# A change to a kernel

A Trainium2 kernel in Tile. Each change is traced through the code before it is run; then its result is given, and at the end why.

## The inputs

From the reference program:

~~~python
D_MODEL = 1024
BATCH = 1
SEQ = 2048
DEPTH = 1
CHUNK = 64
MIX_WIDTH = D_MODEL
POOL_WIDTH = MIX_WIDTH // 2
POOL_WINDOWS = (2, 4, 8, 16)
POOL_GROUPS = len(POOL_WINDOWS)
POOL_GROUP_DIM = POOL_WIDTH // POOL_GROUPS
DN_WIDTH = MIX_WIDTH - POOL_WIDTH
DN_HEADS = 4
DN_HEAD_DIM = DN_WIDTH // DN_HEADS
CONV_K = 4
IN_COLS = POOL_WIDTH + 4 * DN_WIDTH + 2 * DN_HEADS
MEM_LEN = 256
XA_HEADS = 4
XA_HEAD_DIM = D_MODEL // XA_HEADS
D_FF = 4 * D_MODEL
EPS = 1e-6
kernel_name = "hymba_pool_gdn_memxattn_layer"
_drawn_inputs = setup_inputs
def setup_inputs(seed: int = 0) -> dict:
    key = jax.random.key(seed)
    ks = jax.random.split(key, 24)
    def nrm(k, shape, scale):
        return jax.random.normal(k, shape, jnp.float32) * scale
    def gain(k, shape):
        return 1.0 + 0.05 * jax.random.normal(k, shape, jnp.float32)
    L = DEPTH
    return {
        "x": nrm(ks[0], (BATCH, SEQ, D_MODEL), 1.0),
        "mem": nrm(ks[1], (BATCH, MEM_LEN, D_MODEL), 1.0),
        "norm_mix_g": gain(ks[2], (L, D_MODEL)),
        "w_in": nrm(ks[3], (L, D_MODEL, IN_COLS), D_MODEL ** -0.5),
        "w_pool": nrm(ks[4], (L, POOL_GROUPS, POOL_GROUP_DIM, POOL_GROUP_DIM), POOL_GROUP_DIM ** -0.5),
        "pool_scale": gain(ks[5], (L, POOL_WIDTH)),
        "conv_w": nrm(ks[6], (L, CONV_K, 3 * DN_WIDTH), CONV_K ** -0.5),
        "a_log": jnp.log(jax.random.uniform(ks[7], (L, DN_HEADS), jnp.float32, 1.0, 16.0)),
        "dt_bias": 0.5 + 0.1 * jax.random.normal(ks[8], (L, DN_HEADS), jnp.float32),
        "dn_out_norm_g": gain(ks[9], (L, DN_HEAD_DIM)),
        "w_out": nrm(ks[10], (L, MIX_WIDTH, D_MODEL), MIX_WIDTH ** -0.5),
        "norm_xattn_g": gain(ks[11], (L, D_MODEL)),
        "mem_norm_g": gain(ks[12], (L, D_MODEL)),
        "w_xq": nrm(ks[13], (L, D_MODEL, D_MODEL), D_MODEL ** -0.5),
        "w_xk": nrm(ks[14], (L, D_MODEL, D_MODEL), D_MODEL ** -0.5),
        "w_xv": nrm(ks[15], (L, D_MODEL, D_MODEL), D_MODEL ** -0.5),
        "w_xo": nrm(ks[16], (L, D_MODEL, D_MODEL), D_MODEL ** -0.5),
        "norm_mlp_g": gain(ks[17], (L, D_MODEL)),
        "w_up": nrm(ks[18], (L, D_MODEL, D_FF), D_MODEL ** -0.5),
        "w_down": nrm(ks[19], (L, D_FF, D_MODEL), D_FF ** -0.5),
        "final_norm_g": gain(ks[20], (D_MODEL,)),
    }
def setup_inputs(seed=0):
    import zlib
    import numpy as np
    out = dict(_drawn_inputs(seed))
    spreads = {}
    factors = {'dt_bias': 8.0,
     'dn_out_norm_g': 3.243,
     'norm_xattn_g': 8.0,
     'mem_norm_g': 8.0,
     'norm_mlp_g': 6.526}
    for name, (base, spread) in spreads.items():
        noise = np.random.default_rng([zlib.crc32(name.encode()), seed]).standard_normal(out[name].shape)
        drawn = base * np.exp(spread * noise) if base else spread * noise
        out[name] = __import__('jax').numpy.asarray(drawn.astype(out[name].dtype))
    for name, factor in factors.items():
        out[name] = (out[name] * factor).astype(out[name].dtype)
    return out
~~~

## The kernel

This version passes the check below. Parts that the changes do not touch are left out, as marked.

~~~python
from contextlib import ExitStack
import concourse.bass as bass
import concourse.tile as tile
from concourse import bass_utils, mybir
from concourse.masks import make_identity
from concourse._compat import with_exitstack
F32 = mybir.dt.float32
F32R = mybir.dt.float32r
BF16 = mybir.dt.bfloat16
AF = mybir.ActivationFunctionType
ALU = mybir.AluOpType
P = 128
# ... lines 13 to 17 left out
TB = 512
NB = S // TB
NT = TB // P
# ... lines 21 to 27 left out
def hymba_layer(ctx: ExitStack, tc: tile.TileContext, x, mem, norm_mix_g, w_in, w_pool, pool_scale, conv_w,
                a_log, dt_bias, dn_out_norm_g, w_out, norm_xattn_g, mem_norm_g, w_xq, w_xk, w_xv, w_xo,
                norm_mlp_g, w_up, w_down, final_norm_g, out):
# ... lines 31 to 35 left out
    wp = ctx.enter_context(tc.tile_pool(name="wp", bufs=3))
    sm = ctx.enter_context(tc.tile_pool(name="sm", bufs=2))
# ... lines 38 to 40 left out
    ps_dl = ctx.enter_context(tc.tile_pool(name="ps_dl", bufs=2, space=bass.MemoryType.PSUM))
    yT_d = [dram.tile([D, TB], F32, tag=f"yT_d{i}", name=f"yT_d{i}") for i in range(NB)]
    wop_d = dram.tile([TB, D], F32, tag="wop_d", name="wop_d")
# ... lines 44 to 47 left out
    NS = NB // 2
# ... lines 49 to 58 left out
        return ps_tr.tile([P, 512], F32, tag="tr", name=nm)
    def dl_tile(nm):
        return ps_dl.tile([P, 512], F32, tag="dl", name=nm)
# ... lines 62 to 68 left out
        raw = wp.tile([P, SW], F32, tag="w32", name=f"ws_{nm}")[:, :a * n]
        nc.sync.dma_start(raw.rearrange("p (a n) -> p a n", a=a), src)
        hi = wp.tile([P, SW], F32R, tag="whi", name=f"wh_{nm}")[:, :a * n]
        lo = wp.tile([P, SW], F32R, tag="wlo", name=f"wl_{nm}")[:, :a * n]
        split_ps(hi, lo, raw)
        return hi.rearrange("p (a n) -> p a n", a=a), lo.rearrange("p (a n) -> p a n", a=a)
    def split_ps(hi, lo, ps, gain=None):
        if gain is None:
            nc.scalar.copy(hi, ps)
            nc.vector.tensor_tensor(lo, ps, hi.bitcast(F32), ALU.subtract)
        else:
            nc.scalar.activation(hi, ps, AF.Copy, scale=gain)
            nc.vector.scalar_tensor_tensor(lo, ps, gain, hi.bitcast(F32), ALU.mult, ALU.subtract)
# ... lines 82 to 85 left out
    def powmh(dst, src, add):
        nc.scalar.activation(dst, src, AF.Copy, bias=add)
        nc.gpsimd.tensor_tensor(dst, dst, mhalf[:, :dst.shape[-1]], ALU.pow)
    def rms_scale(dst, src, nm):
        ss = sm.tile([P, 1], F32, tag="ss", name=f"ss_{nm}", bufs=4)
        nc.scalar.activation(dst, src, AF.Square, scale=1.0 / 32, accum_out=ss)
        rs = sm.tile([P, 1], F32, tag="rs", name=f"rs_{nm}", bufs=4)
        powmh(rs, ss, EPS)
        return rs
    w_in_v = w_in.rearrange("(k p) c -> p k c", p=P)
    hctx = ctx.enter_context(ExitStack())
    hp = hctx.enter_context(tc.tile_pool(name="hp", bufs=8, side="right"))
    rctx = ctx.enter_context(ExitStack())
    xp = rctx.enter_context(tc.tile_pool(name="xp", bufs=4, side="right"))
    cvp = rctx.enter_context(tc.tile_pool(name="cvp", bufs=2, side="right"))
    def quad(w, kh, nh):
        return w[kh * TB:(kh + 1) * TB, nh * TB:(nh + 1) * TB]
# ... lines 103 to 107 left out
    def y_half(key, kh):
        if key == "o":
            return wop_d if kh == 0 else w_out[TB:D, :]
        return y_mat(key)[kh * TB:(kh + 1) * TB, :]
    def y_quad(key, kh, nh):
        return y_half(key, kh)[:, nh * TB:(nh + 1) * TB]
    def sums(key, alloc, eng):
        W = TB // 2
        src = [y_half(key, kh).rearrange("(c p) (a n) -> c p a n", p=P, a=2) for kh in range(2)]
        units = [(c, h) for c in range(4) for h in range(2)]
        def fetch(u):
            c, h = units[u]
            t_ = alloc(f"cb_{key}_{u}")
# ... lines 121 to 125 left out
        for u, (c, h) in enumerate(units):
# ... lines 127 to 129 left out
            c0 = c % 2 * TB + h * W
# ... lines 131 to 140 left out
    with ExitStack() as actx:
        dp = actx.enter_context(tc.tile_pool(name="dp", bufs=1))
        d2 = actx.enter_context(tc.tile_pool(name="d2", bufs=2))
        sma = actx.enter_context(tc.tile_pool(name="sma", bufs=2))
        def transposed_operand(src_tiles, ntok, gain, nm):
            res = []
            per = 512 // ntok
            for d0 in range(0, KC, per):
                hi = hp.tile([P, 512], F32R, tag="hhi", name=f"hhi_{nm}_{d0}")
                lo = hp.tile([P, 512], F32R, tag="hlo", name=f"hlo_{nm}_{d0}")
                for dd in range(per):
                    d = d0 + dd
                    pt = tr_tile(f"ptr_{nm}_{d}")
                    for t, st in enumerate(src_tiles):
# ... lines 155 to 157 left out
                    res.append((hi[:, sl], lo[:, sl]))
            return res
        threads = []
        def step():
            for th in list(threads):
                try:
                    next(th)
# ... lines 165 to 172 left out
        class Blk:
            pass
        def x_load(b):
            bk = Blk()
            bk.xts = []
            for t in range(NT):
                xt = xp.tile([P, D], F32, tag="xt", name=f"xt_{b}_{t}")
                nc.sync.dma_start(xt, x[b * TB + t * P:b * TB + (t + 1) * P, :])
                jk = d2.tile([P, D], BF16, tag="jk", name=f"jk_{b}_{t}", bufs=1)
                rs = rms_scale(jk, xt, f"x{b}_{t}")
                nc.vector.tensor_scalar_mul(xt, xt, rs)
                bk.xts.append(xt)
# ... lines 185 to 224 left out
        def load_consts():
# ... lines 226 to 231 left out
            nc.sync.dma_start(dtb, dt_bias.partition_broadcast(P))
            nc.sync.dma_start(nega, a_log.partition_broadcast(P))
# ... lines 234 to 236 left out
            nc.scalar.activation(nega, nega, AF.Exp)
            nc.vector.tensor_scalar_mul(nega, nega, -1.0)
        def proj_tm(b, bk, c0, n, done):
# ... lines 240 to 243 left out
            for t in range(NT):
# ... lines 245 to 249 left out
                done(t, ps)
                yield
        def proj_cm(b, bk, c0, done):
            for cc in range(0, 512, 256):
                ws = [wsplit(w_in_v[:, 4 * i:4 * i + 4, c0 + cc:c0 + cc + 256], 4, 256, f"in{b}_{c0 + cc}_{i}")
                      for i in range(2)]
                for c in range(2):
# ... lines 257 to 263 left out
                    done(cc // P + c, ps)
                    yield
        def gates(b, bk):
# ... lines 267 to 270 left out
            nc.vector.scalar_tensor_tensor(ab, ba, -1.0, ba, ALU.mult, ALU.max)
            nc.scalar.activation(ab, ab, AF.Exp, scale=-1.0)
            mnb = sma.tile([P, NT, H], F32, tag="mnb", name=f"mnb_{b}")
            nc.vector.tensor_scalar_min(mnb, bb, 0.0)
            nc.scalar.activation(mnb, mnb, AF.Exp)
            den = sma.tile([P, NT, H], F32, tag="den", name=f"den_{b}")
            nc.vector.tensor_scalar_add(den, ab[:, :, 0:4], 1.0)
            nc.vector.reciprocal(den, den)
            beta = sma.tile([P, NT, H], F32, tag="beta", name=f"beta_{b}")
            nc.vector.tensor_tensor(beta, mnb, den, ALU.mult)
            nc.scalar.activation(ab, ab, AF.Ln, bias=1.0)
            gg = sma.tile([P, NT, H], F32, tag="gg", name=f"gg_{b}")
            nc.vector.scalar_tensor_tensor(gg, aa, 0.0, ab[:, :, 4:8], ALU.max, ALU.add)
            nc.vector.tensor_tensor(gg, gg, nega.unsqueeze(1).broadcast_to([P, NT, H]), ALU.mult)
# ... lines 285 to 290 left out
            def masked(t):
                res = []
                for i, tag in enumerate(("gm", "hx")):
                    m_ = d2.tile([P, H, P], F32R, tag=tag, name=f"gm{i}_{b}_{t}")
                    nc.gpsimd.tensor_tensor(m_, inc4, gs[i].bitcast(F32)[:, t, :].unsqueeze(2).broadcast_to([P, H, P]),
                                            ALU.mult)
                    res.append(m_)
# ... lines 298 to 306 left out
            nc.scalar.activation(dec.rearrange("p a t h -> p (a t h)"), pg[:, :48], AF.Exp)
# ... lines 308 to 311 left out
            nc.vector.tensor_tensor(bk.kds, tail, beta, ALU.mult)
            bk.gates = True
            for t in range(NT):
# ... lines 315 to 317 left out
                if t + 2 < NT:
                    ms_.append(masked(t + 2))
                for h in range(H):
                    nc.scalar.activation(at[t][:, h, :], pd[:, h * P:(h + 1) * P], AF.Exp, bias=lnb[:, t, h:h + 1])
                nc.gpsimd.tensor_tensor(at[t], at[t], inc4, ALU.mult)
                yield
            bk.decay = True
        def conv_silu(b, ps, ch, dst):
# ... lines 326 to 333 left out
            for j in range(1, 4):
                nc.vector.scalar_tensor_tensor(a5, raw[:, j:j + 512], g_cv[:, j, ch:ch + 1], a5, ALU.mult, ALU.add)
# ... lines 336 to 341 left out
        def sumsq(pt, nm):
            ss = sma.tile([P, NT], F32, tag="sq4", name=f"sq4_{nm}", bufs=6)
            for t in range(NT):
                jk = d2.tile([P, P], BF16, tag="jq", name=f"jq_{nm}_{t}")
                nc.scalar.activation(jk, pt[:, t * P:(t + 1) * P], AF.Square, accum_out=ss[:, t:t + 1])
            return ss
        def k_head(b, bk, h, ps):
# ... lines 349 to 356 left out
            nc.vector.tensor_tensor(kd[:, h], pt.rearrange("p (t c) -> p t c", t=NT),
                                    rk.unsqueeze(2).broadcast_to([P, NT, P]), ALU.mult)
# ... lines 359 to 364 left out
            while not hasattr(bk, "gates"):
                yield
            nc.gpsimd.tensor_tensor(kd[:, h], kd[:, h], bk.kds[:, :, h:h + 1].broadcast_to([P, NT, P]), ALU.mult)
        def q_head(b, bk, h, ps):
# ... lines 369 to 372 left out
            nc.gpsimd.tensor_scalar(bk.sq[:, :, h], ss, float(P), float(P) * EPS, ALU.mult, ALU.add)
# ... lines 374 to 381 left out
        def inverse(b, bk):
            while bk.nk < H or not hasattr(bk, "decay"):
# ... lines 384 to 386 left out
            for t in range(NT):
# ... lines 388 to 391 left out
                nc.vector.tensor_tensor(UT[:, 4 * t:4 * t + 4, :], pu.rearrange("p (h c) -> p h c", h=H), bk.at[t],
                                        ALU.mult)
# ... lines 394 to 403 left out
            with tc.high_priority():
                for i in range(31, 0, -1):
                    w = 32 - i
                    tv = tb[:, :i * w].rearrange("p (r c) -> p r c", r=i)
                    nc.vector.tensor_tensor(tv, ub[:, 0:i, i:i + 1].broadcast_to([64, i, w]),
                                            xb[:, i:i + 1, i:32].broadcast_to([64, i, w]), ALU.mult)
# ... lines 410 to 416 left out
            threads.append(horner(b, bk, (0, 2)))
            threads.append(horner(b, bk, (1, 3)))
        def horner(b, bk, ts):
            UT = bk.UT
            for t in ts:
# ... lines 422 to 428 left out
                pv = dl_tile(f"pvt_{b}_{t}")
                for h in range(H):
                    nc.tensor.matmul(pv[:, h * P:(h + 1) * P], lhsT=UT[:, 4 * t + h, :], rhs=dT[:, h, :],
                                     start=True, stop=True)
                vT = d2.tile([P, H, P], F32, tag="vT", name=f"vT_{b}_{t}")
                nc.vector.tensor_tensor(vT, pv.rearrange("p (h c) -> p h c", h=H),
                                        offm.unsqueeze(1).broadcast_to([P, H, P]), ALU.mult)
# ... lines 436 to 450 left out
        def qk(b, bk):
            while bk.nq < H or bk.nk < H or not hasattr(bk, "UT"):
                yield
            nc.gpsimd.tensor_tensor(bk.sq, bk.sq, mhalf.rearrange("p (t h) -> p t h", t=NT), ALU.pow)
            for t in range(NT):
# ... lines 456 to 459 left out
                nc.vector.tensor_tensor(bk.at[t], pq.rearrange("p (h c) -> p h c", h=H), bk.at[t], ALU.mult)
                yield
            bk.qk = True
        def chain(b, bk):
            while not (hasattr(bk, "qk") and bk.nv == H):
                yield
            vv, kT, qT, kd, at, UT = bk.vv, bk.kT, bk.qT, bk.kd, bk.at, bk.UT
            for t in range(NT):
                while t not in bk.T:
# ... lines 469 to 471 left out
                if not fst:
# ... lines 473 to 476 left out
                    for h in range(H):
                        nc.vector.scalar_tensor_tensor(vv[:, h, t, :], p1[:, h * P:(h + 1) * P],
                                                       bk.ngam[:, t, h:h + 1], vv[:, h, t, :], ALU.mult, ALU.add)
# ... lines 480 to 484 left out
                    nc.vector.tensor_tensor(oq, p2.rearrange("p (h c) -> p h c", h=H),
                                            bk.gam[:, t, :].unsqueeze(2).broadcast_to([P, H, P]), ALU.mult)
# ... lines 487 to 494 left out
                if not (b == NB - 1 and t == NT - 1):
# ... lines 496 to 501 left out
                    else:
                        for h in range(H):
                            nc.vector.scalar_tensor_tensor(Sst[:, h, :], Sst[:, h, :], bk.tot[:, t, h:h + 1],
                                                           p5[:, h * P:(h + 1) * P], ALU.mult, ALU.add)
# ... lines 506 to 514 left out
                threads.append(y_tile(b, bk, t))
                yield
        def y_tile(b, bk, t):
            vv, sq, zt = bk.vv, bk.sq, bk.zt
            ov = vv[:, :, t, :]
            ms = sma.tile([P, H], F32, tag="ms", name=f"ms_{b}_{t}", bufs=4)
            for h in range(H):
                jk = d2.tile([P, P], BF16, tag="jq", name=f"jo_{b}_{t}_{h}")
                nc.scalar.activation(jk, vv[:, h, t, :], AF.Square, accum_out=ms[:, h:h + 1])
            s2 = sma.tile([P, H], F32, tag="s2", name=f"s2_{b}_{t}", bufs=4)
            nc.gpsimd.tensor_tensor(s2, sq[:, t, :], sq[:, t, :], ALU.mult)
            nc.gpsimd.tensor_tensor(s2, s2, ms, ALU.mult)
            nc.gpsimd.tensor_scalar(s2, s2, 1.0 / P, EPS, ALU.mult, ALU.add)
            nc.gpsimd.tensor_tensor(s2, s2, mhalf[:, :H], ALU.pow)
            nc.gpsimd.tensor_tensor(s2, s2, sq[:, t, :], ALU.mult)
            while bk.nz < NT:
                yield
            nc.gpsimd.tensor_tensor(zt[t], zt[t], s2.unsqueeze(2).broadcast_to([P, H, P]), ALU.mult)
            nc.vector.tensor_tensor(zt[t], zt[t], ov, ALU.mult)
# ... lines 534 to 539 left out
            nc.scalar.activation(yst, py.rearrange("p (h c) -> p h c", h=H), AF.Copy, scale=g_dn)
            nc.scalar.dma_start(yT_d[b][TB:D, t * P:(t + 1) * P].rearrange("(h p) s -> p h s", p=P), yst)
        def pool_group(b, g, ps):
# ... lines 543 to 549 left out
            while sh < w:
# ... lines 551 to 555 left out
            nc.vector.scalar_tensor_tensor(po[:, 0:512], cur[:, 15:527], 1.0 / w, raw[:, 15:527],
                                           ALU.mult, ALU.subtract)
            if b == 0:
                nc.vector.tensor_tensor(po[:, 0:w], cur[:, 15:15 + w], invc[:, 0:w], ALU.mult)
# ... lines 560 to 565 left out
        def w_pool_out():
            def transposed(g):
# ... lines 568 to 572 left out
                nc.scalar.activation(wpT, pwt[:, :P], AF.Copy, scale=g_psc[:, g:g + 1])
# ... lines 574 to 576 left out
            for g in range(4):
# ... lines 578 to 580 left out
                for hf in range(2):
                    wo = ht(f"wo_{g}_{hf}")
                    nc.sync.dma_start(wo, w_out[g * P:(g + 1) * P, hf * 512:(hf + 1) * 512])
                    wn = ht(f"wn_{g}_{hf}")
                    pw = acc_tile(f"pw_{g}_{hf}")
                    nc.tensor.matmul(pw, lhsT=wpT, rhs=wo, start=True, stop=True)
                    nc.scalar.copy(wn, pw)
                    nc.scalar.dma_start(wop_d[g * P:(g + 1) * P, hf * 512:(hf + 1) * 512], wn)
                yield
        def mem_proj(wsrc, dst, nm):
            mts = []
            for t in range(2):
                ss = sma.tile([P, 2], F32, tag="ss2", name=f"ss2_{nm}_{t}")
                halves = []
                for i in range(2):
# ... lines 596 to 598 left out
                    nc.scalar.activation(jk, mt, AF.Square, scale=1.0 / 32, accum_out=ss[:, i:i + 1])
                    halves.append(mt)
                rs = sma.tile([P, 1], F32, tag="rs", name=f"rsm_{nm}_{t}", bufs=4)
                nc.gpsimd.tensor_tensor(rs, ss[:, 0:1], ss[:, 1:2], ALU.add)
                powmh(rs, rs, EPS)
                for mt in halves:
                    nc.vector.tensor_scalar_mul(mt, mt, rs)
                mts.append(halves)
            yield
            mT = []
            for d0 in range(0, KC, 2):
                hi = hp.tile([P, 512], F32R, tag="hhi", name=f"mhi_{nm}_{d0}")
                lo = hp.tile([P, 512], F32R, tag="hlo", name=f"mlo_{nm}_{d0}")
                for dd in range(2):
# ... lines 613 to 619 left out
                    mT.append((hi[:, sl], lo[:, sl]))
# ... lines 621 to 635 left out
        def mem_load(src, nm):
            sv = src.rearrange("(k p) m -> p k m", p=P)
            res = []
            for i in range(4):
                raw = ht(f"{nm}st_{i}")
                nc.sync.dma_start(raw.rearrange("p (k m) -> p k m", k=2), sv[:, 2 * i:2 * i + 2, :])
# ... lines 642 to 646 left out
        def mem_qk():
# ... lines 648 to 650 left out
            def prep(h):
                qs = []
                for i in range(4):
                    q_ = ht(f"wq_{h}_{i}").rearrange("p (k e) -> p k e", k=2)
                    nc.sync.dma_start(q_, wq_v[:, 2 * i:2 * i + 2, h * 256:(h + 1) * 256])
                    qs.append(q_)
                wqT = []
                for e in range(2):
                    hi = wp.tile([P, SW], F32R, tag="whi", name=f"wqh_{h}_{e}")
                    lo = wp.tile([P, SW], F32R, tag="wlo", name=f"wql_{h}_{e}")
# ... lines 661 to 666 left out
                    wqT.append((hi, lo))
# ... lines 668 to 684 left out
        def mem_vo():
            vTm = mem_load(vTm_d, "lv")
            for h in range(H):
                ws = [wsplit(w_xo[(2 * h + e) * P:(2 * h + e + 1) * P, :].unsqueeze(1), 1, D, f"xo_{h}_{e}")
                      for e in range(2)]
                for mc in range(2):
                    for hf in range(2):
                        og = ht(f"ov_{h}_{mc}_{hf}")
                        ps = acc_tile(f"pvo_{h}_{mc}_{hf}")
                        for e in range(2):
                            vh, vl = vTm[2 * h + e]
                            mm3(ps, vh[:, mc * P:(mc + 1) * P], vl[:, mc * P:(mc + 1) * P],
# ... lines 697 to 699 left out
                        nc.scalar.dma_start(vwo_d[(2 * h + mc) * P:(2 * h + mc + 1) * P, hf * 512:(hf + 1) * 512], og)
                    yield
        def beside(main, side):
            for _ in main:
                next(side, None)
                yield
            for _ in side:
                yield
        def sums_out():
            for c in range(4):
                ys = [ht(f"so_{c}_{i}") for i in range(4)]
                for i, y_ in enumerate(ys):
# ... lines 712 to 717 left out
                for i, y_ in enumerate(ys):
                    nc.gpsimd.dma_start(sums_d["o"][i, c // 2, :, c % 2 * TB:(c % 2 + 1) * TB], y_)
                yield
        for b in range(NB):
# ... lines 722 to 724 left out
            bk.hn = transposed_operand(bk.xts, TB, g_mix, f"x{b}")
# ... lines 726 to 736 left out
            threads.append(gates(b, bk))
            bk.kT = dp.tile([P, H, TB], F32, tag="kT", name=f"kT_{b}")
            bk.kd = dp.tile([P, H, NT, P], F32, tag="kd", name=f"kd_{b}")
            dense(proj_cm(b, bk, C_K, lambda h, ps: threads.append(k_head(b, bk, h, ps))))
            threads.append(inverse(b, bk))
            bk.qT = dp.tile([P, H, TB], F32, tag="qT", name=f"qT_{b}")
            bk.sq = sma.tile([P, NT, H], F32, tag="sq", name=f"sq_{b}")
            dense(proj_cm(b, bk, C_Q, lambda h, ps: threads.append(q_head(b, bk, h, ps))))
            threads.append(qk(b, bk))
            bk.vv = dp.tile([P, H, NT, P], F32, tag="vv", name=f"vv_{b}")
            dense(proj_cm(b, bk, C_V, lambda h, ps: threads.append(v_head(b, bk, h, ps))))
            threads.append(chain(b, bk))
# ... lines 749 to 759 left out
            else:
                while any(th.gi_code.co_name.endswith("_head") for th in threads):
                    step()
                rctx.close()
                winT = rctx.enter_context(tc.tile_pool(name="winT", bufs=2, side="right", reuse_waits="tile"))
        first = {}
        def prep_first():
            for nm in ("sh", "sl", "th", "tl"):
                first[nm] = [winT.tile([P, D], F32R, tag=nm, name=f"{nm}_f{i}") for i in range(2)]
            for c in range(4):
                for src, hi, lo in ((yT_d[0], "sh", "sl"), (wop_d, "th", "tl")):
                    raw = ht(f"rf_{hi}_{c}")
                    nc.sync.dma_start(raw, src[c * P:(c + 1) * P, 0:TB])
                    sl = slice(c % 2 * TB, (c % 2 + 1) * TB)
# ... lines 774 to 778 left out
        for _ in mem_vo():
            step()
        for _ in range(4):
            next(pf)
            step()
        while threads:
            step()
    hpl = ctx.enter_context(tc.tile_pool(name="hpl", bufs=8, reuse_waits="tile"))
    ap_ = ctx.enter_context(tc.tile_pool(name="ap", bufs=10, reuse_waits="tile"))
    wx = ctx.enter_context(tc.tile_pool(name="wx", bufs=2, reuse_waits="tile"))
    tr = ctx.enter_context(tc.tile_pool(name="tr", bufs=3, reuse_waits="tile"))
    prp = ctx.enter_context(tc.tile_pool(name="prp", bufs=5, reuse_waits="tile"))
    jp = ctx.enter_context(tc.tile_pool(name="jp", bufs=1, reuse_waits="tile"))
    ORDER = (1, 2, 6, 7, 5, 4, 3)
    macros = [(kind, sb, 0) for kind in "osv" for sb in range(NS)]
    macros += [(kind, sb, g) for sb in range(NS) for g in range(DFF // D) for kind in "ud"]
    steps = [(mc, j) for mc in macros for j in ORDER]
    mac = {mc: {} for mc in macros}
    wup_v = w_up.rearrange("(k p) c -> p k c", p=P)
    def wtile(pool, tag, nm, dt=F32, **kw):
        return pool.tile([P, D], dt, tag=tag, name=nm, **kw)
    nraw = [0]
    def loads(n):
        mc, j = steps[n]
        kind, sb, g = mc
        m, nm = mac[mc], f"{n}"
        if kind != "d" and j in (1, 2):
            for q in {1: ("11", "21"), 2: ("12", "22")}[j]:
                k0, c0 = (TB if q[1] == "2" else 0), int(q[0]) - 1
                if kind == "u":
                    src = wup_v[:, k0 // P:k0 // P + 4, g * D + c0 * TB:g * D + (c0 + 1) * TB]
                else:
                    src = {"o": yT_d, "s": n1_d, "v": pT_d}[kind]
                    src = src[2 * sb + c0] if kind == "o" else src[sb][:, c0 * TB:(c0 + 1) * TB]
                    src = src[k0:k0 + TB, :].rearrange("(k p) n -> p k n", p=P)
                m[q] = []
                for i in range(2):
                    t_ = wp.tile([P, SW], F32, tag=("w32", "whi", "wlo")[nraw[0] % 3], name=f"x{q}_{nm}_{i}")[:, :D]
                    nraw[0] += 1
                    nc.sync.dma_start(t_.rearrange("p (k f) -> p k f", k=2), src[:, 2 * i:2 * i + 2, :])
                    m[q].append(t_)
        if n == 0:
            return
        key = {"u": f"n{sb}", "d": f"w{g}"}.get(kind, kind)
        T = m.setdefault("T", {})[j] = []
        for i in range(2):
            if n == 1 and i == 0:
                t_ = wp.tile([P, SW], F32, tag="wlo", name=f"t_{nm}_{i}")[:, :D]
            else:
                t_ = wtile(tr, "tr", f"t_{nm}_{i}")
            if j in (1, 2, 3):
                kh, nh = {1: (0, 0), 2: (1, 0), 3: (1, 1)}[j]
                src = y_quad(key, kh, nh)[i * 2 * P:(i + 1) * 2 * P, :]
                nc.sync.dma_start(t_.rearrange("p (k n) -> p k n", k=2), src.rearrange("(k p) n -> p k n", p=P))
            else:
                nc.sync.dma_start(t_, sums_d[key][{5: 0, 7: 1, 4: 2, 6: 3}[j], i])
            T.append(t_)
    def prep(n):
        mc, j = steps[n]
        kind, sb, g = mc
        m, nm = mac[mc], f"{n}"
        if kind == "d" and j == 1:
            up = mac["u", sb, g]
            m["11"], m["12"], m["21"], m["22"] = up["c11"], up["c21"], up["c12"], up["c22"]
        raw = m[{1: "11", 2: "12", 6: "N", 7: "21", 5: "11", 4: "22", 3: "12"}[j]]
        S, T = m.setdefault("S", {}).setdefault(j, []), m.setdefault("TT", {}).setdefault(j, [])
        w_ = win[(n + 1) % 2]
        known = kind in "osv" and sb > 0
        for i in range(2):
            T.append([wtile(w_, a, f"{a}_{nm}_{i}", F32R) for a in ("th", "tl")])
            if known:
                nc.gpsimd.dma_start(T[i][1].bitcast(F32), lo_d[kind][LO[j], i])
        for i in range(2):
            S.append([wtile(w_, a, f"{a}_{nm}_{i}", F32R) for a in ("sh", "sl")])
            split_ps(*S[i], raw[i])
            yield
            if known:
                nc.scalar.copy(T[i][0], m["T"][j][i])
            else:
                split_ps(*T[i], m["T"][j][i])
                if kind in "osv":
                    nc.sync.dma_start(lo_d[kind][LO[j], i], T[i][1].bitcast(F32))
            yield
    def adds(k, part):
        mc = macros[k]
        kind = mc[0]
        m = mac[mc]
        eng = nc.vector if kind == "d" or k <= NA else nc.gpsimd
        if part == 0:
            for i in range(2):
                eng.tensor_tensor(m["21"][i], m["11"][i], m["21"][i], ALU.subtract)
        elif part == 1:
            m["N"] = [wtile(ap_, "a", f"n_{k}_{i}") if kind == "d" else wtile(wx, "wn", f"n_{k}_{i}") for i in range(2)]
            for i in range(2):
                eng.tensor_tensor(m["N"][i], m["22"][i], m["21"][i], ALU.subtract)
        elif part == 2:
            for i in range(2):
                eng.tensor_tensor(m["11"][i], m["N"][i], m["11"][i], ALU.add)
        else:
            for i in range(2):
                eng.tensor_tensor(m["12"][i], m["12"][i], m["N"][i], ALU.subtract)
    NA = 2 * 3
    cur = {}
    def rows(kind, sb):
        pool, tag = (hpl, "h") if sb == 0 or kind == "d" else (ap_, "a")
        res = [wtile(pool, tag, f"{kind}r{sb}_{t}") for t in range(8)]
        if kind != "s":
            src = x[sb * D:(sb + 1) * D, :] if kind == "o" else h_d[sb]
            for t in range(8):
                nc.sync.dma_start(res[t], src[t * P:(t + 1) * P, :])
        return res
    def open_rows(k):
        if k < len(macros):
            kind, sb, g = macros[k]
            if kind in "osv" or (kind == "d" and g == 0):
                cur[kind, sb] = rows(kind, sb)
    def chains(n):
        mc, j = steps[n]
# ... lines 897 to 904 stand in the diff
        start, last = j in (1, 2, 5), j in (4, 2, 3)
        if start:
            if alpha:
                m[key] = [acc_tile(f"A{nm}_{t}") for t in range(4)]
            else:
                m[key] = [(tr_tile if t < 2 else dl_tile)(f"B{nm}_{t}") for t in range(4)]
        for t in range(4):
            ps = m[key][t]
            for c in range(4):
                sh, sl = S[c // 2]
                th, tl = T[c // 2]
                a0, b0 = c % 2 * TB + t * P, c % 2 * TB
                for i_, (l_, r_) in enumerate(((sh, th), (sh, tl), (sl, th))):
                    nc.tensor.matmul(ps, lhsT=l_[:, a0:a0 + P], rhs=r_[:, b0:b0 + TB],
                                     start=start and c == 0 and i_ == 0, stop=last and c == 3 and i_ == 2,
                                     skip_group_check=True)
            yield lambda t=t, ps=ps: {"u": evac_up, "s": evac_sc}.get(kind, evac_add)(n, j, t, ps)
    def evac_up(n, j, t, ps):
        m, nm = mac[steps[n][0]], f"{n}"
        q = {1: "c11", 2: "c11", 6: "c12", 7: "c22", 5: "c22", 4: "c21", 3: "c12"}[j]
        if t == 0 and q not in m:
            m[q] = [wtile(ap_, "a", f"{q}_{nm}_{i}") for i in range(2)]
        whole = m[q][t // 2]
        o_ = whole[:, t % 2 * TB:t % 2 * TB + TB]
        if j in (1, 6, 7):
            nc.scalar.copy(o_, ps)
            return
        if j == 4:
            nc.scalar.activation(o_, ps, AF.Relu)
# ... lines 934 to 942 stand in the diff
        r, c0 = PLACE[j]
        h_ = cur[kind, sb][r + t]
        sl = slice(c0 * TB, c0 * TB + TB)
        nc.vector.tensor_tensor(h_[:, sl], ps, h_[:, sl], ALU.add)
# ... lines 947 to 953 stand in the diff
        r, c0 = PLACE[j]
        pr = cur[kind, sb][r + t][:, c0 * TB:(c0 + 1) * TB]
        if j in (1, 6, 7):
            nc.scalar.copy(pr, ps)
            return
        src = ps
        if j != 4:
            nc.vector.tensor_tensor(pr, ps, pr, ALU.add)
            src = pr
        sv, pv = [v.rearrange("p (h m) -> p h m", h=2) for v in (src, pr)]
        mx = sm.tile([P, 2], F32, tag="mx", name=f"mx{n}_{t}", bufs=4)
# ... lines 965 to 981 stand in the diff
        hs = cur[kind, sb][4 * half:4 * half + 4]
        ss = sm.tile([P, 4], F32, tag="ss4", name=f"ss{kind}{sb}_{half}", bufs=2)
        for t, h_ in enumerate(hs):
            jk = jp.tile([P, D], BF16, tag="jk", name=f"nj{kind}{sb}_{half}_{t}")
            nc.scalar.activation(jk, h_, AF.Square, scale=1.0 / 32, accum_out=ss[:, t:t + 1])
            nc.sync.dma_start(h_d[sb][(4 * half + t) * P:(4 * half + t + 1) * P, :], h_)
            if t == 1:
                yield
        rs = sm.tile([P, 4], F32, tag="rs4", name=f"rs{kind}{sb}_{half}", bufs=2)
        powmh(rs, ss, EPS)
        yield
        if kind == "o":
            rowsc[sb, half] = pair = [sm.tile([P, 4], F32, tag=f"rw{i}", name=f"rw{i}_{sb}_{half}", bufs=4)
                                      for i in range(2)]
            nc.vector.tensor_scalar_mul(pair[0], rs, 0.0625)
            nc.vector.tensor_scalar_mul(pair[1], rs, -0.0625)
        else:
            for t, h_ in enumerate(hs):
                nc.vector.tensor_scalar_mul(h_, h_, rs[:, t:t + 1])
        yield
    def turned(kind, sb):
        gain = {"o": g_xat, "s": None, "v": g_mlp}[kind]
        for half in (1, 0):
            dst = {"o": n1_d, "s": pT_d, "v": n3_d}[kind][sb][:, half * TB:(half + 1) * TB]
            src = cur[kind, sb][4 * half:4 * half + 4]
            for d0 in range(0, KC, 2):
                pts = []
                for d in (d0, d0 + 1):
                    pt = (tr_tile if d % 2 else dl_tile)(f"pt{kind}{sb}_{half}_{d}")
                    for t in range(4):
                        nc.tensor.transpose(pt[:, t * P:(t + 1) * P], src[t][:, d * P:(d + 1) * P], ident)
                    pts.append((d, pt))
                def out_(pts=pts):
                    for d, pt in pts:
                        nr = prp.tile([P, TB], F32, tag="pw", name=f"nr{kind}{sb}_{half}_{d}")
                        if d % 2 == 0:
                            if gain is None:
                                nc.scalar.copy(nr, pt)
                            else:
                                nc.scalar.activation(nr, pt, AF.Copy, scale=gain[:, d:d + 1])
                        elif gain is None:
                            nc.vector.tensor_copy(nr, pt)
                        else:
                            nc.vector.tensor_scalar_mul(nr, pt, gain[:, d:d + 1])
                        nc.sync.dma_start(dst[d * P:(d + 1) * P, :], nr)
                yield out_
    plan = {}
    full = (2, 2, 3, 3, 4, 4, 5, 5)
    late = (3, 3, 4, 4, 5, 5, 6, 6)
    for k, i, where in (("s", 0, full), ("v", 1, full), ("n0", 5, (4, 4, 4, 5, 5, 5, 6, 6)), ("w0", 6, late),
                        ("w1", 7, full), ("n1", 8, late), ("w2", 9, full), ("w3", 11, full)):
        alloc = {0: lambda nm: wtile(ap_, "a", nm), 5: lambda nm: wtile(hpl, "h", nm)}
        alloc = alloc.get(max(i - 1, 0) if i < 2 else i, lambda nm: wtile(wx, "wn", nm))
# ... lines 1035 to 1102 stand in the diff
            loads(n + 2)
        if n + 1 < len(steps):
# ... lines 1105 to 1111 stand in the diff
            adds(k, 2)
# ... lines 1113 to 1119 stand in the diff
    m0["S"] = {1: list(zip(first["sh"], first["sl"]))}
    m0["TT"] = {1: list(zip(first["th"], first["tl"]))}
# ... lines 1122 to 1128 stand in the diff
    for _ in prep(1):
        pass
    adds(0, 0)
    adds(0, 1)
    E_ = mybir.EngineType
    with tc.manual_schedule(engines={E_.PE}):
# ... lines 1135 to 1143 stand in the diff
        'w_out', 'norm_xattn_g', 'mem_norm_g', 'w_xq', 'w_xk', 'w_xv', 'w_xo', 'norm_mlp_g', 'w_up', 'w_down',
        'final_norm_g']
_OUTS = [((1, S, D), 'float32')]
def kernel(**inputs):
    import numpy as _np
    import concourse.bacc as _bacc
    import concourse.tile as _tile
    from concourse import mybir as _mybir
    from concourse.bass_utils import run_bass_kernel_spmd as _run
    nc = _bacc.Bacc("TRN2", target_bir_lowering=False, num_devices=1)
    arrays, args = {}, []
    for name in _INS:
        a = _np.ascontiguousarray(inputs[name])
        arrays[f"in_{name}_dram"] = a
        args.append(nc.dram_tensor(f"in_{name}_dram", a.shape, _mybir.dt.from_np(a.dtype), kind="ExternalInput").ap())
    for i, (shape, dtype) in enumerate(_OUTS):
        dt = _mybir.dt.from_np(_np.dtype(dtype))
        args.append(nc.dram_tensor(f"out_{i}_dram", shape, dt, kind="ExternalOutput").ap())
    with _tile.TileContext(nc) as tc:
        hymba_layer(tc, *args)
    r = _run(nc, [arrays], core_ids=[0])
    got = tuple(r.results[0][f"out_{i}_dram"] for i in range(len(_OUTS)))
    return got[0]
~~~

## The check

Each version is built for the chip and then run in the instruction-level simulator with its race detector on. The run must end, and the outputs must be finite and agree with the reference within bounds. A version can fail by a data race, a semaphore race, a deadlock, NaN or inf, wrong values, a read of memory that it has not written, or a refusal by the build. The simulator fills memory that was never written with NaN and refuses most reads of bytes that still belong to an earlier tile. Tile gives a tile its slot at its first write; tiles of one tag take their slots in the order in which the code first writes them, while other ready work may be reordered; a deadlock over slots is found when the kernel is built. The race detector takes semaphore waits and drains, with what follows from them, as order. Queue order serves between TensorE's matmuls and transposes, except in the row-tile case below; on another engine it does not order a compute instruction's write after an earlier compute instruction's read, whatever the distance. It also counts as data races, when nothing orders them, two engines on one PSUM bank and 32-partition quadrant, reads included; two matmuls from different row tiles of one tiling mode into one bank and quadrant; and two Pool instructions in which different Q7 cores both read or both write the same 16 partitions, the cores being counted from each operand's start partition. A wait on an engine's compute instruction covers its earlier compute instructions. Most reads of SBUF or PSUM bytes last written under another tensor's name are refused, padding included.

## Change 1, to the kernel above

~~~diff
--- before.py
+++ after.py
@@ -897,8 +897,9 @@
         kind, sb, g = mc
         m, nm = mac[mc], f"{n}"
         if kind == "d" and g == DFF // D - 1 and j == 1:
-            m["gf"] = wtile(wx, "wn", f"gf{sb}")
-            nc.sync.dma_start(m["gf"], final_norm_g.partition_broadcast(P))
+            m["gf"] = [prp.tile([P, TB], F32, tag="pw", name=f"gf{sb}_{i}") for i in range(2)]
+            for i in range(2):
+                nc.sync.dma_start(m["gf"][i], final_norm_g[i * TB:(i + 1) * TB].partition_broadcast(P))
         S, T = m["S"].pop(j), m["TT"].pop(j)
         alpha = j in (1, 6, 7, 4)
         key = "A" if alpha else "B"
@@ -934,9 +935,11 @@
         else:
             nc.vector.tensor_tensor(o_, ps, o_, ALU.add)
         if t % 2 == 1:
-            if j != 4:
-                nc.scalar.activation(whole, whole, AF.Relu)
-            nc.scalar.activation(whole, whole, AF.Square)
+            def rest():
+                if j != 4:
+                    nc.scalar.activation(whole, whole, AF.Relu)
+                nc.scalar.activation(whole, whole, AF.Square)
+            return rest
     PLACE = {1: (0, 0), 2: (0, 0), 6: (0, 1), 7: (4, 1), 5: (4, 1), 4: (4, 0), 3: (0, 1)}
     def evac_add(n, j, t, ps):
         (kind, sb, g), _ = steps[n]
@@ -947,7 +950,9 @@
         if kind == "d" and g == DFF // D - 1 and j in (4, 3):
             jk = jp.tile([P, D], BF16, tag="jk", name=f"fj{sb}_{r + t}")
             rs = rms_scale(jk, h_, f"f{sb}_{r + t}")
-            nc.vector.scalar_tensor_tensor(h_, h_, rs, mac[kind, sb, g]["gf"], ALU.mult, ALU.mult)
+            for i, gf in enumerate(mac[kind, sb, g]["gf"]):
+                hv = h_[:, i * TB:(i + 1) * TB]
+                nc.vector.scalar_tensor_tensor(hv, hv, rs, gf, ALU.mult, ALU.mult)
             nc.sync.dma_start(out[sb * D + (r + t) * P:sb * D + (r + t + 1) * P, :], h_)
     def evac_sc(n, j, t, ps):
         (kind, sb, g), _ = steps[n]
@@ -965,17 +970,19 @@
         nc.vector.tensor_reduce(mx, sv, mybir.AxisListType.X, ALU.max)
         rs, nrs = rowsc[sb, r // 4]
         nc.vector.tensor_scalar_mul(mx, mx, nrs[:, t:t + 1])
-        sx = sm.tile([P, 2], F32, tag="sx", name=f"sx{n}_{t}", bufs=4)
-        for i in range(2):
-            nc.scalar.activation(pv[:, i, :], sv[:, i, :], AF.Exp, bias=mx[:, i:i + 1], scale=rs[:, t:t + 1],
-                                 accum_out=sx[:, i:i + 1])
         def rest():
-            nc.vector.reciprocal(sx, sx)
-            nc.scalar.activation(pv[:, 0, :], pv[:, 0, :], AF.Copy, scale=sx[:, 0:1])
-            if sb == 0:
-                nc.scalar.activation(pv[:, 1, :], pv[:, 1, :], AF.Copy, scale=sx[:, 1:2])
-            else:
-                nc.vector.tensor_scalar_mul(pv[:, 1, :], pv[:, 1, :], sx[:, 1:2])
+            sx = sm.tile([P, 2], F32, tag="sx", name=f"sx{n}_{t}", bufs=4)
+            for i in range(2):
+                nc.scalar.activation(pv[:, i, :], sv[:, i, :], AF.Exp, bias=mx[:, i:i + 1], scale=rs[:, t:t + 1],
+                                     accum_out=sx[:, i:i + 1])
+            def scaled():
+                nc.vector.reciprocal(sx, sx)
+                nc.scalar.activation(pv[:, 0, :], pv[:, 0, :], AF.Copy, scale=sx[:, 0:1])
+                if sb == 0:
+                    nc.scalar.activation(pv[:, 1, :], pv[:, 1, :], AF.Copy, scale=sx[:, 1:2])
+                else:
+                    nc.vector.tensor_scalar_mul(pv[:, 1, :], pv[:, 1, :], sx[:, 1:2])
+            return scaled
         return rest
     rowsc = {}
     def squares(kind, sb, half):
@@ -1035,68 +1042,72 @@
         for idx in where:
             plan.setdefault((i, idx), []).append((k, alloc))
     gens = {}
-    def sum_units(i, idx):
-        for k, alloc in plan.get((i, idx), ()):
+    def sum_units(i, idx, half=None):
+        todo = plan.get((i, idx), ())
+        if half is not None:
+            todo = todo[:1] if half == 0 else todo[1:]
+        for k, alloc in todo:
             if k not in gens:
                 gens[k] = sums(k, alloc, nc.vector if i <= NA else nc.gpsimd)
             next(gens[k])
     held, sq, tu = [], {}, {}
-    def flush():
-        while held:
-            r_ = held.pop(0)()
-            if r_ is not None:
-                rests.append(r_)
-    rests = []
+    then, outs = [], []
+    def after(fs):
+        return [r_ for r_ in [f_() for f_ in fs] if r_ is not None]
     def step_fixed(n):
         k, idx = divmod(n, 7)
         mc = macros[k]
         loads(n + 2)
-        if idx == 5 and k < NA:
+        if idx == 5 and (k < NA or k == NA):
             open_rows(k + 1)
         pr = prep(n + 1)
-        if 0 < k <= NA and idx == 0:
+        side = 0 < k <= NA
+        normed = side and macros[k - 1][0] != "s"
+        if side and idx == 0:
             tu[k] = turned(*macros[k - 1][:2])
         for t, ev in enumerate(chains(n)):
-            old, rests[:] = rests[:], []
-            if t == 0:
-                flush()
+            if t < 2:
                 next(pr, None)
                 next(pr, None)
-                for r_ in old:
-                    r_()
-            else:
-                for r_ in old:
-                    r_()
-                flush()
+            second = after(held)
+            held[:] = []
+            if t == 1:
+                for _ in pr:
+                    pass
+                if normed and idx == 0:
+                    next(sq[k - 1, 1])
+                if normed and idx == 1:
+                    next(sq[k - 1, 0])
+                if 0 < idx < 3:
+                    adds(k, idx + 1)
+            third = after(second)
+            after(outs)
+            outs[:] = []
+            after(then)
+            then[:] = third
+            if side and (idx, t) in ((0, 3), (2, 0), (2, 1), (2, 2), (2, 3), (3, 0), (3, 1), (3, 2)):
+                outs.append(next(tu[k]))
+            held.append(ev)
+            if k < NA and mc[0] != "s" and idx == 6:
                 if t == 1:
-                    for _ in pr:
-                        pass
-                    if 0 < k <= NA and idx == 0 and macros[k - 1][0] != "s":
-                        next(sq[k - 1, 1])
-                    if 0 < k <= NA and idx == 1 and macros[k - 1][0] != "s":
-                        next(sq[k - 1, 0])
-                    if idx == 6 and k < NA:
-                        adds(k + 1, 0)
-                    if 0 < idx < 3:
-                        adds(k, idx + 1)
-                if t == 3 and idx == 6 and k < NA:
-                    adds(k + 1, 1)
-            if 0 < k <= NA and (idx, t) in ((0, 3), (2, 0), (2, 1), (2, 2), (2, 3), (3, 0), (3, 1), (3, 2)):
-                held.append(next(tu[k]))
-            held.append(ev)
-            if k < NA and mc[0] != "s":
-                if idx == 6 and t == 1:
                     sq[k, 1] = squares(mc[0], mc[1], 1)
+                if t in (1, 2):
                     next(sq[k, 1])
-                if idx == 6 and t == 2:
-                    next(sq[k, 1])
-            if 0 < k <= NA and macros[k - 1][0] != "s":
-                if idx == 0 and t == 1:
+            if normed and idx == 0:
+                if t == 1:
                     sq[k - 1, 0] = squares(*macros[k - 1][:2], 0)
+                if t in (1, 2):
                     next(sq[k - 1, 0])
-                if idx == 0 and t == 2:
-                    next(sq[k - 1, 0])
-        sum_units(k, idx)
+            if idx == 6 and k < NA and t % 2 == 1:
+                adds(k + 1, t // 2)
+            if t % 2 == 1:
+                sum_units(k, idx, t // 2)
+    def close_fixed():
+        second = after(held)
+        third = after(second)
+        after(outs)
+        after(then)
+        after(third)
     def step_free(n):
         k, idx = divmod(n, 7)
         if n + 2 < len(steps):
@@ -1105,7 +1116,8 @@
             for _ in prep(n + 1):
                 pass
         if idx == 0:
-            open_rows(k)
+            if k > NA + 1:
+                open_rows(k)
             adds(k, 0)
             adds(k, 1)
         elif idx == 1:
@@ -1113,7 +1125,7 @@
             adds(k, 3)
         sum_units(k, idx)
         for ev in chains(n):
-            ev()
+            after(after(after([ev])))
     loads(0)
     loads(1)
     m0 = mac[macros[0]]
@@ -1122,7 +1134,7 @@
     loads(2)
     open_rows(0)
     for ev in chains(0):
-        ev()
+        after(after(after([ev])))
     rctx.close()
     hctx.close()
     win = [ctx.enter_context(tc.tile_pool(name=f"win{i}", bufs=2, side="right", reuse_waits="tile")) for i in range(2)]
@@ -1135,9 +1147,7 @@
         with tc.manual_schedule(engines={E_.Activation, E_.DVE, E_.Pool}):
             for n in range(1, 7 * (NA + 1)):
                 step_fixed(n)
-            for r_ in rests:
-                r_()
-            flush()
+            close_fixed()
         for n in range(7 * (NA + 1), len(steps)):
             step_free(n)
 _INS = ['x', 'mem', 'norm_mix_g', 'w_in', 'w_pool', 'pool_scale', 'conv_w', 'a_log', 'dt_bias', 'dn_out_norm_g',
~~~

### Trace

1. The hunks, in order.
- `chains`: `gf` becomes two `[P, TB]` tiles of `prp` tag "pw" (5 slots), no longer one `wx` "wn" tile.
- `evac_up`: the Relu/Square on `whole` move into a returned `rest`.
- `evac_add`: the final scale runs as two column halves.
- `evac_sc`: Exp and `sx` move into `rest`, which returns `scaled`.
- `sum_units`: gets a `half` argument.
- `step_fixed`: new lists `then` and `outs`. It reorders evacuations, transposed-tile outputs, `adds` and sums, touching tags "tr", "dl", "a", "pw", "h". `open_rows(7)` moves to k=6, idx 5.
- `step_free` and the `chains(0)` loop: `after(after(after([ev])))`. `close_fixed` drains the lists.

2. The macros. With S=2048, NB=4 and NS=2: k=0..5 are o0, o1, s0, s1, v0, v1; k=6 is u(0,0), k=7 is d(0,0), k=13 is d(0,3) and k=21 is d(1,3). NA=6, and the fixed part runs `range(1, 7 * (NA + 1))`, n=1..48, so k=6 is still scheduled by hand.

3. `gf` in "pw". Do two long-lived tiles starve the other users? The printed "pw" user is `turned`, whose last call is at k=6, idx 3; `gf` is first written at k=13 and again at k=21. Two of 5 slots are taken, after `turned` has ended. `gf[0]` and `gf[1]` are each filled by a DMA before the `scalar_tensor_tensor` that reads them. Shapes match: `hv` and `gf` are both `[P, 512]`. Closed.

4. `evac_sc`. When j=4, `sv` views `ps`, and Exp now sits in `rest`. Does a later matmul overwrite `ps` first? `third = after(second)` runs `rest` in the same iteration as the evacuation, and A is written again only as new tiles in the next macro. `scaled` runs one iteration later; for j=3, t=3 that is (idx 0, t 1) of the next macro, and the first transposes come at (0,3). Closed by `(0, 3)`.

5. `evac_up` values. `rest` captures `whole` and `j`, which are arguments or locals of its own call, so there is no late binding. It runs in the same iteration, and the c tiles are read from k=7 on. Closed.

6. `sum_units`. At k=5, idx 4 has three entries: one is done at t=1 and two at t=3. At idx 6 the last n0 unit is issued in n=41. `loads(44)`, the first read of `sums_d["n0"]`, is called in n=42. Closed.

7. `open_rows(7)` at n=47. It takes eight "h" tiles. v0's rows are last read by the transposes at k=5, idx 3, and the n0 sums use "h" up to k=5, idx 6. `step_free` skips k=7 through `k > NA + 1`, so `cur` is not opened twice. k=15 is still opened. Closed.

8. Order of outputs and evacuations. The old loop did `held.append(next(tu[k]))` and then `held.append(ev)`, so a flush ran the transposed-tile output before the evacuation. The new loop does `second = after(held)`, then `third`, then `after(outs)`: the evacuation is now written before the output of the same iteration. ScalarE keeps the written order here, under `manual_schedule(engines={E_.Activation, E_.DVE, E_.Pool})`. The Trainium skill says the ScalarE queue is strict FIFO. Does any evacuation wait on something that the output behind it must release?

9. Slots of `ap_` "a" at k=6 (10 in all). v1's rows have sb=1 and kind "v", so `rows` picks `(ap_, "a")`: 8 slots. They are read by `turned("v", 1)` during k=6. `evac_up` at idx 0 (j=1) writes c11, two more tiles. That makes 10 of 10.
At idx 2 (j=6) `q` is "c12", a new pair of "a" tiles. Its first write is `nc.scalar.copy(o_, ps)` for t=0, run in iteration (2,1). It must wait until a v1 row tile is released.

10. When are v1 rows released? `turned` goes through half 1 (rows 4..7) in four calls, (0,3), (2,0), (2,1), (2,2), with d pairs 0/1, 2/3, 4/5, 6/7. Each of the four rows is read by the d=6 and d=7 transposes, so none is free before the call at (2,2). Rows 0..3 are read until (3,2). c12's first tile therefore needs the (2,2) transposes.

11. What do the (2,2) transposes need? d=6 uses `dl_tile`, and `ps_dl` has `bufs=2`. The "dl" tiles in written order: d=0 at (0,3), B2 and B3 in idx 1, d=2 at (2,0), d=4 at (2,1), d=6 at (2,2). B2 is evacuated in (1,3) and B3 in (2,0), so d=2 and d=4 take those two slots. d=6 needs the slot of d=2, which is freed by `out_` of (2,0). For even d with `gain` = `g_mlp`, that is `nc.scalar.activation(nr, pt, AF.Copy, scale=gain[:, d:d + 1])`, on ScalarE.

12. The ScalarE order in iteration (2,1): the copies of `prep`, then `second` (the copy into c12's first tile), later `after(outs)` (the copy out of d=2). The cycle is: c12 copy → a v1 row slot → d=6 transposes → the dl slot of d=2 → `out_` of (2,0) → behind the c12 copy on ScalarE. Every link is a slot count or a fixed order.

13. Could something break it? c11 cannot leave, since k=7 reads it. Nothing releases rows 4..7 earlier: the half-1 squares are finished by k=6, idx 0, and the transposes remain. The old order is consistent with these counts: `out_` of (2,0) came before the c12 copy, so d=6 found a slot, (2,2) ran and rows 4..7 came free. The later `out_` of (2,1) stood behind the blocked copy, and d=6 did not need it. The count agrees with the passing code, and the swap alone closes the cycle.

14. Earlier macros, k=1..5. Their evacuations write into rows that `open_rows` already loaded, not into new "a" tiles, so the swapped order closes no such cycle. k=6 is the first u macro and the only one in the fixed part. The remaining changes, `close_fixed` and the triple `after`, run every returned callable: evacuation, `rest`, `scaled`. Closed.

15. Weighing. The halves of `gf`, the delayed Exp, the split sums and the earlier `open_rows` all close. The swap of `after(held)` and `after(outs)` leaves a circular wait at k=6, idx 2, over "a" and "dl" slots, on every schedule that honours the manual order. A slot deadlock is found while the kernel is built, so the forecast is a deadlock, met before any value is computed.

Verdict before the run: it deadlocks (chance of passing: 4 in 100).

### Result

The version deadlocked.

~~~text
DeadlockException: Deadlock detected!
Tile x21_56_0_14870 (needed by I-14871, InstDMACopy from kernel.py::818) is waiting for a slot of tag 'whi' of pool 'wp' (bufs=3); all of that tag's slots are held by x11_42_1_13440, x12_43_0_13542, x22_43_1_13548.
Tile dr1_0_19145 (needed by I-19153, InstDMACopy from kernel.py::888) is waiting for a slot of tag 'h' of pool 'hpl' (bufs=8); all of that tag's slots are held by dr0_0_14236, dr0_1_14237, dr0_2_14238, dr0_3_14239, dr0_4_14240, dr0_5_14241, dr0_6_14242, dr0_7_14243.
Tile x22_57_0_14963 (needed by I-14964, InstDMACopy from kernel.py::818) is waiting for a slot of tag 'wlo' of pool 'wp' (bufs=3); all of that tag's slots are held by x11_56_0_14866, x12_43_1_13544, x21_56_1_14872.
Tile c12_44_0_13912 (needed by I-13914, InstTensorCopy from kernel.py::931) is waiting for a slot of tag 'a' of pool 'ap' (bufs=10); all of that tag's slots are held by c11_42_0_13706, c11_42_1_13707, vr1_0_12695, vr1_1_12696, vr1_2_12697, vr1_3_12698, vr1_4_12699, vr1_5_12700, vr1_6_12701, vr1_7_12702.
Tile ptv1_1_6_13952 (needed by I-13953, InstMatmult from kernel.py::1019) is waiting for a slot of tag 'dl' of pool 'ps_dl' (bufs=2); all of that tag's slots are held by ptv1_1_2_13884, ptv1_1_4_13923.
Tile t_47_1_13993 (needed by I-13994, InstDMACopy from kernel.py::834) is waiting for a slot of tag 'tr' of pool 'tr' (bufs=3); all of that tag's slots are held by t_46_0_13855, t_46_1_13857, t_47_0_13991.
Tile x12_57_0_14959 (needed by I-14960, InstDMACopy from kernel.py::818) is waiting for a slot of tag 'w32' of pool 'wp' (bufs=3); all of that tag's slots are held by x11_42_0_13438, x11_56_1_14868, x22_43_0_13546.
If the tiles on a line above must be live at the same time, raise bufs= for their tag or give some of them another tag.
  line 1172, in kernel: with _tile.TileContext(nc) as tc:
~~~

## Trying a fix

Steps 8 to 13 found this. `c12_44_0` lacks an "a" slot (`c11_42` pair, eight `vr1` rows); `ptv1_1_6` lacks a "dl" slot (`ptv1_1_2`, `ptv1_1_4`). `outs` must run before `held`. Lines about `x12_57_0`, `x22_57_0`, `x21_56_0`, `t_47_1` and `dr1_0` name later tiles.

~~~diff
--- before.py
+++ after.py
@@ -1070,4 +1070,6 @@
                 next(pr, None)
                 next(pr, None)
+            after(outs)
+            outs[:] = []
             second = after(held)
             held[:] = []
@@ -1082,6 +1084,4 @@
                     adds(k, idx + 1)
             third = after(second)
-            after(outs)
-            outs[:] = []
             after(then)
             then[:] = third
~~~

The output of `ptv1_1_2` now precedes the c12 copy on ScalarE, so `ptv1_1_6` gets its slot and rows 4 to 7 release four "a" slots, enough for c12 and c22; rows 0 to 3 serve c21. `prep` still precedes both, but waits only for the previous step's matmuls and loaded data. `close_fixed` meets an empty `outs`. A value fault or a slot cycle through left-out lines remains the smaller risk. Chance of passing: 86 in 100.

The patched version passed the check.

The run confirms that the moved `after(outs)` breaks the cycle; the patched version was not run on a chip. The patch cures the fault. It gives up the evacuation-first order in every side macro, k=1 to 6, though the cycle stood only at k=6. The forecast's "waits only for the previous step's matmuls and loaded data" is false: `raw` is also a computed tile, such as "N" from `adds(k, 1)`.

## Why change 1 failed

The rule that decides the case is a wait cycle over slots: a first write in a full tag must not stand, on an engine whose order is fixed, ahead of work that the release of its slot depends on. It comes from the code and the message. The kernel before the change was protected because it appended the transpose output to `held` ahead of `ev`. The message's other waits are likely backlog behind this pair.

On a chip. The build stops while the instructions are being ordered, so no program exists and nothing reaches a chip.

The trace in hindsight. Steps 9 to 12 decided it.

Step 14 is false in "Their evacuations write into rows that `open_rows` already loaded". `rows` loads only `if kind != "s"`, so at k=2 and k=3 `evac_sc` makes the first write to its rows. No such cycle follows: s0 uses "h" while o1's "a" rows are turned, and s1 uses "a" while s0's "h" rows are turned.

Step 5 is false in "the c tiles are read from k=7 on": `prep(49)` is called in n=48, k=6, and reads c11, whose last add, Relu and Square were written in iteration (2, 0).

Step 13's account of the old order leaves out d=7, whose "tr" slot count is not printed. The patched version keeps the changes of steps 3 to 7, settling those doubts for the check.

To carry over. When evacuations are reordered on a manually scheduled engine, check for each first write of a tile in a full tag whether the reads that must release a slot depend on work now queued behind that write. Recheck the one macro whose evacuations open new tiles while the previous macro's rows fill the same tag.
